# A change to a kernel

A Trainium2 kernel in raw Bass. Each change is traced through the code before it is run; then its result is given, and at the end why.

## The inputs

From the reference program:

~~~python
D_MODEL = 1024
BATCH = 1
SEQ = 512
DEPTH = 2
GRID_W = 64
CTX_LEN = 256
NORM_EPS = 1e-6
SSM_HEADS = 16
SSM_HEAD_DIM = 64
SSM_INNER = SSM_HEADS * SSM_HEAD_DIM
SSM_STATE = 128
SSM_GROUPS = 2
SSM_GN = SSM_GROUPS * SSM_STATE
SSM_XBC = SSM_INNER + 2 * SSM_GN
SSM_PROJ = SSM_INNER + SSM_XBC + 2 * SSM_HEADS
SSM_CONV_W = 5
SSD_CHUNK = 128
DT_MIN = 0.001
DT_MAX = 0.1
NA_HEADS = 16
NA_HEAD_DIM = 64
NA_INNER = NA_HEADS * NA_HEAD_DIM
NA_ROWS = 8
NA_COLS = 16
AB_PROJ = SSM_PROJ + 3 * NA_INNER
AB_OUT = SSM_INNER + NA_INNER
GQA_HEADS = 16
GQA_KV_HEADS = 4
GQA_HEAD_DIM = 64
GQA_Q = GQA_HEADS * GQA_HEAD_DIM
GQA_KV = GQA_KV_HEADS * GQA_HEAD_DIM
GQA_PROJ = GQA_Q + 2 * GQA_KV
Q_BLOCK = 128
ROPE_THETA = 10000.0
N_EXPERTS = 32
N_GROUPS = 8
EXPERTS_PER_GROUP = N_EXPERTS // N_GROUPS
TOP_K = 2
D_EXPERT = 512
MOE_BLOCK = 128
kernel_name = "hybrid_ssd_natten_gqa_moe_prefix_dit"
~~~

The reference program's inputs, by name, type and shape:

~~~text
x: float32 [1, 512, 1024]
c: float32 [1, 1024]
ctx: float32 [1, 256, 1024]
c_ctx: float32 [1024]
w_mod: float32 [2, 1024, 6144]
b_mod: float32 [2, 6144]
norm1_g: float32 [2, 1024]
norm2_g: float32 [2, 1024]
final_g: float32 [1024]
ab_w_in: float32 [1, 1024, 5664]
ab_w_out: float32 [1, 2048, 1024]
ssm_conv_w: float32 [1, 5, 1536]
ssm_conv_b: float32 [1, 1536]
ssm_A_log: float32 [1, 2, 16]
ssm_dt_bias: float32 [1, 2, 16]
ssm_D: float32 [1, 16]
ssm_norm_g: float32 [1, 1024]
na_rpb: float32 [1, 16, 15, 31]
gqa_w_in: float32 [1, 1024, 1536]
gqa_w_out: float32 [1, 1024, 1024]
gqa_q_norm: float32 [1, 64]
gqa_k_norm: float32 [1, 64]
router_w: float32 [1024, 32]
router_bias: float32 [32]
moe_w_gate: float32 [2, 32, 1024, 512]
moe_w_up: float32 [2, 32, 1024, 512]
moe_w_down: float32 [2, 32, 512, 1024]
~~~

## The kernel

This version passes the check below. Parts that the changes do not touch are left out, as marked.

~~~python
from contextlib import ExitStack, contextmanager
import concourse.bass as bass
from concourse import mybir
F32 = mybir.dt.float32
F32R = mybir.dt.float32r
BF16 = mybir.dt.bfloat16
I32 = mybir.dt.int32
ALU = mybir.AluOpType
ACT = mybir.ActivationFunctionType
AX = mybir.AxisListType
P = 128
D = 1024
KD = D // P
N_LAT, N_CTX = 512, 256
LT, CT = N_LAT // P, N_CTX // P
NT = LT + CT
TOK = N_LAT + N_CTX
EPS = 1e-6
HEADS, HD = 16, 64
XBC = 1536
O_Z, O_XBC, O_DT, O_Q, O_K, O_V = 0, 1024, 2560, 2592, 3616, 4640
GRID = 64
NEG = -1.0e30
NE, NG, EPG, DE = 32, 8, 4, 512
CAP = TOK
BLK = 128
MOD = 6 * D
C_IDENT, C_ONES, C_TRIF, C_TRIB, C_TRIS, C_NEGF, C_NEGB = [i * P for i in range(7)]
# ... lines 29 to 38 left out
CONV_W = N_LAT + 4 + N_CTX
RAW_W = CONV_W + 4
class Chain:
    def __init__(self, eng, sem):
        self.eng, self.sem, self.n = eng, sem, 0
    def __call__(self, ins):
        ins.then_inc(self.sem, 1)
        self.n += 1
        self.eng.wait_ge(self.sem, self.n)
class Kernel:
    def __init__(self, nc, ctx, io):
        self.nc, self.ctx, self.io = nc, ctx, io
        self.n_sems, self.stage_sems, self.old_sems = 0, [], []
        self.passed = nc.alloc_semaphore("loop_wait_passed")
        self.base = (nc.sbuf_base + 31) // 32 * 32
        self.at = 0
        def region(name, n):
            self.at += n
            return ctx.enter_context(nc.sbuf_tensor(name, [P, n], F32))[:, :]
# ... lines 58 to 63 stand in the diff
        self.r2, self.r3 = self.r23[:, 0:NT * D], self.r23[:, NT * D:]
        self.const = region("const", C_END)
        self.negb = region("negb", TOK)
        self.identb = region("identb", P // 2)
        self.misc_at = self.at
        self.misc = region("misc", MISC)
        self.ps = ctx.enter_context(nc.psum_tensor("ps", [P, 8, 512], F32))
# ... lines 71 to 74 left out
        self.xT = self.xt_r.rearrange("p (k t) -> p k t", k=KD)
        dram = nc.dram_tensor
        self.mods = dram("mods", (2, 2 * MOD), F32).ap()
        self.rpb_flat = dram("rpb_flat", (1, HEADS * 15 * 31 + 128), F32).ap()
        self.rows = dram("rows", (TOK, D), F32).ap()
        self.slots = dram("slots", (NE * CAP, 2), I32).ap()
        self.pairs = dram("pairs", (2 * TOK, D), F32).ap()
    def overlay(self, name, start, n, dtype=F32):
        return self.nc.alloc_sbuf_tensor_at(name, [P, n], dtype, offset=self.base + 4 * start)[:, :]
    def sem(self, name):
        self.n_sems += 1
        s = self.nc.alloc_semaphore(f"{name}_{self.n_sems}")
        self.stage_sems.append(s)
        return s
    @contextmanager
    def stage(self):
        if self.old_sems:
            self.nc.clear_and_free_semaphores(self.old_sems)
        self.old_sems, self.stage_sems = self.stage_sems, []
        with self.nc.Block() as block:
            yield block
# ... lines 96 to 98 left out
def load_stage(k):
    nc, io = k.nc, k.io
# ... lines 101 to 104 left out
    with k.stage() as block:
# ... lines 106 to 119 left out
        def _(dve):
            dve.memset(pad, 0.0).then_inc(zeroed, 1)
            dve.wait_ge(const_in, 16)
            dve.tensor_copy(k.identb.bitcast(BF16), k.ident)
            negb = k.negb.bitcast(BF16).rearrange("p (g t l) -> p g t l", g=2, t=NT)
            for g, col in enumerate((C_NEGF, C_NEGB)):
                for t in range(NT):
# ... lines 127 to 190 stand in the diff
    shifts = scratch[:, 2 * D:4 * D].rearrange("p (c d) -> p c d", c=2)
    g = scratch[:, 4 * D:5 * D] if mod else gains[:, 0, :]
    xn = scratch[:, 5 * D:7 * D].rearrange("p (s d) -> p s d", s=2)
    junk = scratch[:, 7 * D:8 * D]
    stat = k.misc[:, 0:3 * NT].rearrange("p (a t) -> p a t", a=3)
    dst = rows_out if rows_out is not None else out
    with k.stage() as block:
        @block.sync
        def _(sp):
            sp.dma_start(g, g_row.to_broadcast([P, D])).then_inc(g_in, 16)
            if mod:
                for cond in range(2):
                    sp.dma_start(gains[:, cond, :], k.mod_row(cond, mod[0], mod[1])).then_inc(mod_in, 16)
                    sp.dma_start(shifts[:, cond, :], k.mod_row(cond, mod[0], mod[2])).then_inc(mod_in, 16)
            if prefetch:
                prefetch(sp)
            if dst is not None:
                for i, t in enumerate(tiles):
                    sp.wait_ge(rows_ready, i + 1)
                    sp.dma_start(dst[t * P:(t + 1) * P, :], xn[:, i % 2, :]).then_inc(stored[i % 2], 16)
                for s in range(2):
                    sp.wait_ge(stored[s], 16 * (T // 2))
        @block.scalar
        def _(act):
            link = Chain(act, squared)
# ... lines 216 to 230 stand in the diff
                for cond in range(2):
                    dve.scalar_tensor_tensor(out=gains[:, cond, :], in0=gains[:, cond, :], scalar=1.0, in1=g,
                                             op0=ALU.add, op1=ALU.mult).then_inc(gain_ready, 1)
            dve.wait_ge(root, 1)
            dve.reciprocal(stat[:, 2, 0:T], stat[:, 1, 0:T]).then_inc(rooted, 1)
            dve.wait_ge(rooted, 1)
            if mod:
                dve.wait_ge(gain_ready, 2)
# ... lines 239 to 245 stand in the diff
                last = dve.scalar_tensor_tensor(out=xn[:, i % 2, :], in0=src(t), scalar=stat[:, 2, i:i + 1],
                                                in1=gains[:, cond, :], op0=ALU.mult, op1=ALU.mult)
                if mod:
# ... lines 249 to 340 stand in the diff
        at += n
        return rest[:, at - n:at]
    v["conv"] = part(2 * CONV_W).rearrange("p (s n) -> p s n", s=2)
# ... lines 344 to 364 left out
    for nm in ("dt", "adt", "nac", "eac", "etot", "wst", "u0", "u1"):
        v[nm] = small(NT * 32).rearrange("p (t n) -> p t n", t=NT)
# ... lines 367 to 381 stand in the diff
    par_in, par_T, par_ok = k.sem("conv_par_in"), k.sem("conv_par_T"), k.sem("conv_par_ready")
    bc_in, sel_in = k.sem("ssd_bc_in"), k.sem("sel_in")
    padded, conved, silued, chain = k.sem("pads_zeroed"), k.sem("conved"), k.sem("silued"), k.sem("conv_chain")
    turned, copied = k.sem("xs_turned"), k.sem("xs_copied")
# ... lines 386 to 389 left out
    raw, conv = v["raw"], v["conv"]
# ... lines 391 to 409 left out
        def _(pool):
            for c0 in (0, 2 + N_LAT, RAW_W - 2):
                pad = pool.memset(raw[:, :, c0:c0 + (4 if c0 == 2 + N_LAT else 2)], 0.0)
                pad.then_inc(padded, 1)
# ... lines 414 to 528 left out
    yprod, y_ok, chain = k.sem("ydiag_prod"), k.sem("ydiag_taken"), k.sem("ydiag_chain")
    raw = v["raw"]
# ... lines 531 to 590 left out
            def take(h):
                dve.wait_ge(yprod, h + 1)
                dve.scalar_tensor_tensor(out=y4[:, :, h, :], in0=xs4[:, :, h, :], scalar=v["bc"][:, 64 + h:65 + h],
                                         in1=k.ps[:, 4 + h % 2, 0:NT * HD].rearrange("p (t n) -> p t n", t=NT),
                                         op0=ALU.mult, op1=ALU.add).then_inc(y_ok, 1)
# ... lines 596 to 607 left out
def ssd_states_stage(k, v):
    nc = k.nc
    weighted, off_prod, st_prod = k.sem("x_weighted"), k.sem("yoff_prod"), k.sem("state_prod")
    state_ok, y_ok, chain = k.sem("state_ready"), k.sem("yoff_taken"), k.sem("state_chain")
    raw, S, xw, yo = v["raw"], v["state"], v["xw"], v["yo"]
    order = [[LT, LT + 1] + list(range(LT)), [LT + 1, LT] + list(range(LT))[::-1]]
# ... lines 614 to 622 left out
    with k.stage() as block:
# ... lines 624 to 641 left out
        def _(pool):
            for n, (i, d) in enumerate(steps):
                t = order[d][i]
                if i < NT - 1:
                    if i > 0:
                        pool.wait_ge(st_prod, n - 1)
                    pool.tensor_tensor(heads(xw[:, d, :]), heads(v["xs"][:, t, :]), per_head(v["wst"], t, d),
                                       ALU.mult).then_inc(weighted, 1)
        @block.vector
        def _(dve):
            link = Chain(dve, chain)
            for n, (i, d) in enumerate(steps):
# ... lines 654 to 658 left out
                if i < NT - 1:
                    dve.wait_ge(st_prod, n + 1)
                    if i == 0:
                        dve.tensor_copy(S[:, d, :], st_ps(d)).then_inc(state_ok, 1)
                    else:
# ... lines 664 to 677 stand in the diff
    with k.stage() as block:
        @block.vector
        def _(dve):
            for t in range(0, NT, 2):
                dve.tensor_tensor(v["y"][:, t, :], v["y"][:, t, :], z[:, t, :], ALU.mult)
        @block.gpsimd
# ... lines 684 to 706 stand in the diff
def attention_stage(k, name, qT, kT, vv, oT, n_ctx_units, bias, pt, pt_ctx):
# ... lines 708 to 712 left out
    pv_done, o_ok, chain = k.sem(f"{name}_pv"), k.sem(f"{name}_o_taken"), k.sem(f"{name}_chain")
# ... lines 714 to 716 left out
    bias_in = [k.sem(f"{name}_bias_in{s}") for s in range(2)]
    bias_ok = k.sem(f"{name}_bias_masked")
    groups = []
# ... lines 720 to 730 left out
    with k.stage() as block:
# ... lines 732 to 810 left out
        def _(dve):
# ... lines 812 to 840 left out
            def take(i):
                h, is_ctx, _ = groups[i]
                a, b = (N_LAT, N_LAT + N_CTX) if is_ctx else (0, N_LAT)
                r = (h % 2) * HD
                dve.wait_ge(pv_done, i + 1)
# ... lines 846 to 853 stand in the diff
                    maximum(n)
                if 1 <= n <= N:
                    normalise(n - 1)
# ... lines 857 to 876 stand in the diff
    load_gates.count = 16 * conds
    def evacuate(which, eng, j, ps, link):
        t, n = where[j]
# ... lines 880 to 886 stand in the diff
    logit, sig, chain = k.sem("logits"), k.sem("sigmoid"), k.sem("route_chain")
    mask_ok, ranked, dest_ok = k.sem("choice_mask"), k.sem("ranks"), k.sem("slots_known")
    fill_ok, filled, put, idx_in = k.sem("fill_made"), k.sem("table_filled"), k.sem("slots_put"), k.sem("slots_in")
    at = 0
    def part(*shape):
# ... lines 892 to 902 left out
    rw = part(KD, NE)
    rb = part(NE)
    s, sb, prod = part(T, NE), part(T, NE), part(T, NE)
# ... lines 906 to 910 left out
    M = part(T, NE)
# ... lines 912 to 922 left out
        def _(sp):
            sp.dma_start(rw, io["router_w"].rearrange("(k p) e -> p k e", p=P)).then_inc(rw_in, 16)
            sp.dma_start(rb, io["router_bias"].rearrange("(a e) -> a e", a=1).to_broadcast([P, NE])).then_inc(rb_in, 16)
            sp.wait_ge(fill_ok, 2)
            sp.dma_start(k.slots.rearrange("(p n) w -> p n w", p=P), fill).then_inc(filled, 16)
            sp.wait_ge(put, 2 * T * 16)
            sp.dma_start(r["idxs"], k.slots.rearrange("(e c) w -> c e w", c=CAP)[0:P]).then_inc(idx_in, 16)
            sp.wait_ge(idx_in, 16)
# ... lines 931 to 958 left out
        def _(act):
            act.wait_ge(logit, 1)
            act.activation(s, k.ps[:, 7, 0:T * NE].rearrange("p (t e) -> p t e", t=T), ACT.Sigmoid).then_inc(sig, 1)
# ... lines 962 to 1017 left out
    W = KD * DE
    raw = k.overlay("expert_raw", k.results_at, 3 * W)
    parts = k.overlay("expert_parts", k.big_at, 6 * W, F32R)
# ... lines 1021 to 1023 left out
    for i, (nm, kk) in enumerate((("wg", KD), ("wu", KD), ("wd", DE // P))):
# ... lines 1025 to 1034 left out
    r["xT"] = [[tiles(turned, (2 * s + j) * D, KD, P) for j in range(2)] for s in range(2)]
    hidden = k.overlay("expert_hidden_T", k.big_at + 6 * W + 2 * D, 2 * DE, F32R)
    r["hT"] = [tiles(hidden, j * DE, DE // P, P) for j in range(2)]
    plain = k.overlay("more_rows_T", k.big_at, D + 2 * DE)
    r["more_xT"], r["more_hT"], r["more_sg"] = tiles(plain, 0, KD, P), tiles(plain, D, DE // P, P), plain[:, D + DE:]
    r["w_in"] = {n: [k.nc.alloc_semaphore(f"{n}{p}_in_{k.n_sems}") for p in range(2)] for n in KINDS}
    r["gate"] = k.xt_r[:, 4 * D:6 * D].rearrange("p (c d) -> p c d", c=2)
    return r
KINDS = ("wg", "wu", "wd")
def load_piece(k, layer, r, eng, n, p, e):
    src = k.io[{"wg": "moe_w_gate", "wu": "moe_w_up", "wd": "moe_w_down"}[n]]
# ... lines 1046 to 1050 left out
def split_products(pe, out, stat, move, first=True, last=True):
    for i, (a, b) in enumerate(THREE):
        mm = pe.matmul(out, stat[a], move[b], start=(first and i == 0), stop=(last and i == 2))
    return mm
# ... lines 1055 to 1078 left out
    hi_ok = {n: k.sem(f"{n}_high") for n in KINDS}
    lo_ok = {n: k.sem(f"{n}_low") for n in KINDS}
    used = {n: k.sem(f"{n}_prod") for n in KINDS}
    x_in, y_out = k.sem("rows_in"), k.sem("pair_rows_out")
    x_turned, xhi_ok, xT_ok, silu_ok, hid_ok = (k.sem("rows_T"), k.sem("rows_T_high"), k.sem("rows_T_low"),
                                                k.sem("gate_silu"), k.sem("hidden"))
# ... lines 1085 to 1094 left out
        k.stage_sems += [s for n in KINDS for s in r["w_in"][n]]
# ... lines 1096 to 1181 left out
            def high(n, p, e):
                act.wait_ge(r["w_in"][n][p], 16 * (e + 1))
                wait_from(act, used[n], 2 * e - 1 + p)
                act.activation(piece(r[n + "_hi"], p), piece(r[n], p), ACT.Copy).then_inc(hi_ok[n], 1)
# ... lines 1186 to 1221 left out
            def low(n, p, e):
                dve.wait_ge(hi_ok[n], 2 * e + 1 + p)
                dve.tensor_tensor(piece(r[n + "_lo"], p), piece(r[n], p), piece(r[n + "_hi"], p).bitcast(F32),
                                  ALU.subtract).then_inc(lo_ok[n], 1)
            def low_rows_T(s, e):
                dve.wait_ge(xhi_ok, e + 1)
                dve.tensor_tensor(r["xT"][s][1], x_ps, r["xT"][s][0].bitcast(F32), ALU.subtract).then_inc(xT_ok, 1)
# ... lines 1229 to 1252 left out
    nc, io = k.nc, k.io
    w_in, idx_in, x_in, y_out = k.sem("more_w_in"), k.sem("more_idx_in"), k.sem("more_rows_in"), k.sem("more_pairs_out")
    gu_done, d_done, x_turned, xT_ok = k.sem("more_gu"), k.sem("more_down"), k.sem("more_rows_T"), k.sem("more_rows_T_copied")
    silu_ok, hid_ok, h_turned, hT_ok, y_ok = (k.sem("more_silu"), k.sem("more_hidden"), k.sem("more_hidden_T"),
                                              k.sem("more_hidden_T_copied"), k.sem("more_y"))
    J = T * P // BLK - 1
    wg, wu, wd, yo, hid, xb, idx = [r[n] for n in ("wg", "wu", "wd", "yo", "hid", "xb")] + [r["idx"][0]]
    xT, hT, sg = r["more_xT"], r["more_hT"], r["more_sg"]
# ... lines 1261 to 1278 left out
        def _(pool):
            more = pool.value_load(r["more"][0:1, 0:1], min_val=0, max_val=1)
            with pool.If(more > 0):
                for n in blocks(pool):
                    wait_alone(k, pool, idx_in, 16 * n)
                    gather_rows(k, pool, xb, idx).then_inc(x_in, 16)
                    wait_alone(k, pool, y_ok, n)
                    scatter_rows(k, pool, T, yo, idx).then_inc(y_out, 16)
                    wait_alone(k, pool, y_out, 16 * n)
# ... lines 1288 to 1331 left out
        def _(dve):
            more = dve.value_load(r["more"][0:1, 0:1], min_val=0, max_val=1)
            with dve.If(more > 0):
                for n in blocks(dve):
                    dve.wait_ge(silu_ok, n)
                    dve.tensor_tensor(hid, sg, k.ps[:, 1, :], ALU.mult).then_inc(hid_ok, 1)
                    dve.wait_ge(d_done, n)
                    dve.tensor_copy(yo, k.ps[:, 2:4, :].rearrange("p a n -> p (a n)")).then_inc(y_ok, 1)
def combine_stage(k, layer, T, r):
    nc = k.nc
    gate_in, chain, done = k.sem("moe_gate_in"), k.sem("combine_chain"), k.sem("combined")
# ... lines 1343 to 1345 left out
    with k.stage() as block:
        @block.sync
        def _(sp):
            for cond in range(conds):
                sp.dma_start(r["gate"][:, cond, :], k.mod_row(cond, layer, 5)).then_inc(gate_in, 16)
            for t in range(T):
                if t >= 2:
                    sp.wait_ge(done, t - 1)
                for c in range(2):
                    sp.dma_start(buf[:, t % 2, c, :], k.pairs[(c * T + t) * P:(c * T + t + 1) * P, :])\
                        .then_inc(y_in[t % 2], 16)
        @block.vector
        def _(dve):
            link = Chain(dve, chain)
            dve.wait_ge(gate_in, 16 * conds)
            for t in range(T):
# ... lines 1362 to 1366 left out
                link(dve.tensor_tensor(a, a, r["gate"][:, 0 if t < LT else 1, :], ALU.mult))
                dve.tensor_tensor(k.h[:, t, :], k.h[:, t, :], a, ALU.add).then_inc(done, 1)
def moe(k, layer, T, xT_scratch):
# ... lines 1370 to 1374 left out
    norm_stage(k, lambda t: k.h[:, t, :], range(T), k.io["norm2_g"][layer:layer + 1, :], (layer, 4, 3), k.xT,
               k.rw[:, 0:8 * D], rows_out=k.rows, prefetch=first_expert)
    router_stage(k, T, r)
# ... lines 1378 to 1391 stand in the diff
    KV = 4
    H2 = HD // 2
    g_in, tab, chain, sq, root = k.sem("qk_gain_in"), k.sem("rope_tables"), k.sem("rope_chain"), k.sem("qk_squared"), k.sem("qk_root")
    q_ok, k_ok, v_ok, turned, copied = k.sem("q_roped"), k.sem("k_roped"), k.sem("v_doubled"), k.sem("qk_T"), k.sem("qk_T_copied")
    q, kv = g["q"], g["kv"]
# ... lines 1397 to 1400 left out
    at = 128 + 8 * LT * H2
    sq_q = g["small"][:, at:at + LT * HEADS].rearrange("p (t h) -> p t h", t=LT)
    sq_k = g["small"][:, at + 64:at + 64 + NT * KV].rearrange("p (t h) -> p t h", t=NT)
    tmp = g["tmp"]
# ... lines 1405 to 1408 left out
    with k.stage() as block:
        @block.sync
        def _(sp):
            sp.dma_start(gains[:, 0, :], io["gqa_q_norm"].to_broadcast([P, HD])).then_inc(g_in, 16)
            sp.dma_start(gains[:, 1, :], io["gqa_k_norm"].to_broadcast([P, HD])).then_inc(g_in, 16)
# ... lines 1414 to 1432 left out
        def _(pool):
            vh = kv[:, :, KV * HD:2 * KV * HD].rearrange("p t (h n) -> p t h n", n=HD)
            for c in range(2):
                for t in range(NT):
                    op = pool.tensor_copy(g["vd"][:, t, :, c * HD:(c + 1) * HD], vh[:, t])
            op.then_inc(v_ok, 1)
# ... lines 1439 to 1476 left out
        def _(pe):
            for i in range(LT + NT):
                if i >= 2:
                    pe.wait_ge(copied, i - 1)
# ... lines 1481 to 1484 left out
                else:
                    t = i - NT
                    pe.wait_ge(q_ok, t + 1)
                    for c in range(KD):
                        tr = pe.transpose(k.ps[:, 2 * (i % 2) + c // 4, (c % 4) * P:(c % 4 + 1) * P],
# ... lines 1490 to 1510 stand in the diff
    pt_ctx = k.rw[:, 20224:20224 + 4 * N_CTX].rearrange("p (s k t) -> p s k t", s=2, k=CT)
    def rows_of(ap, h, a, b):
        r = (h % 2) * HD
# ... lines 1514 to 1544 stand in the diff
        load_stage(k)
        modulation_stage(k)
# ... lines 1547 to 1573 left out
    for col, f in ((C_COS, np.cos), (C_SIN, np.sin)):
# ... lines 1575 to 1583 left out
def kernel(**inputs):
# ... lines 1585 to 1589 left out
    arrays, io = {}, {}
    const, sel = shape_constants()
    for name, a in [(n, inputs[n]) for n in _INS] + [("const", const), ("sel", sel)]:
        a = _np.ascontiguousarray(a)
        arrays[f"in_{name}_dram"] = a
        io[name] = nc.dram_tensor(f"in_{name}_dram", a.shape, _mybir.dt.from_np(a.dtype), kind="ExternalInput").ap()
# ... lines 1596 to 1600 left out
~~~

## The check

Each version is built for the chip and then run in the instruction-level simulator with its race detector on. The run must end, and the outputs must be finite and agree with the reference within bounds. A version can fail by a data race, a semaphore race, a deadlock, NaN or inf, wrong values, a read of memory that it has not written, or a refusal by the build. The simulator fills memory that was never written with NaN and refuses most reads of bytes that still belong to an earlier tile.

## Change 1, to the kernel above

~~~diff
--- before.py
+++ after.py
@@ -58,6 +58,7 @@
         self.h = region("stream", NT * D).rearrange("p (t d) -> p t d", t=NT)
         self.big_at = self.at
         self.xt_r = region("xt", NT * D)
+        self.work_at = self.at
         self.rw = region("work", 21600)
         self.results_at = self.at
         self.r23 = region("results", 2 * NT * D)
@@ -127,64 +128,62 @@
                     dve.tensor_copy(negb[:, g, t, :], k.const[:, col:col + P])
 def modulation_stage(k):
     nc, io = k.nc, k.io
-    cond_in, cond_T, cond_ready = k.sem("cond_in"), k.sem("cond_T"), k.sem("cond_ready")
-    bias_in, prod_done, added, stored = k.sem("bmod_in"), k.sem("mod_prod"), k.sem("mod_added"), k.sem("mods_out")
-    SLOTS, CH = 4, 512
-    w_in = [k.sem(f"wmod_in{s}") for s in range(SLOTS)]
-    n_chunks = 2 * MOD // CH
+    cond_in, cond_T, silu_ok, hi_ok = k.sem("cond_in"), k.sem("cond_T"), k.sem("cond_silu"), k.sem("cond_high")
+    CH = 512
     c_rows = k.misc[0:16, 0:P]
     c_cols = k.misc[:, P:P + 16]
-    wring = k.rw[:, 0:SLOTS * KD * CH].rearrange("p (s k n) -> p s k n", s=SLOTS, k=KD)
-    row = k.r23[0:2, :]
+    parts = k.overlay("cond_parts", k.misc_at + 2 * P, 32, F32R)
+    c_hi, c_lo = parts[:, 0:16], parts[:, 16:32]
     with k.stage() as block:
         @block.sync
         def _(sp):
             sp.dma_start(c_rows[0:8, :], io["c"].rearrange("a (k p) -> (a k) p", p=P)).then_inc(cond_in, 16)
             sp.dma_start(c_rows[8:16, :], io["c_ctx"].rearrange("(k p) -> k p", p=P)).then_inc(cond_in, 16)
-            for cond in range(2):
-                sp.dma_start(row[cond:cond + 1, :],
-                             io["b_mod"].rearrange("(a l) n -> a (l n)", a=1)).then_inc(bias_in, 16)
-            for j in range(n_chunks):
-                layer, c0 = divmod(j * CH, MOD)
-                if j >= SLOTS:
-                    sp.wait_ge(prod_done, j - SLOTS + 1)
-                sp.dma_start(wring[:, j % SLOTS],
-                             io["w_mod"][layer, :, c0:c0 + CH].rearrange("(k p) n -> p k n", p=P))\
-                    .then_inc(w_in[j % SLOTS], 16)
-            sp.wait_ge(added, n_chunks)
-            sp.dma_start(k.mods, row).then_inc(stored, 16)
-            sp.wait_ge(stored, 16)
-        @block.scalar
-        def _(act):
-            act.wait_ge(cond_T, 1)
-            act.activation(c_cols, k.ps[:, 7, 0:16], ACT.Silu).then_inc(cond_ready, 1)
         @block.tensor
         def _(pe):
             pe.wait_ge(cond_in, 32)
             pe.transpose(k.ps[:, 7, 0:16], c_rows, k.ident[0:16, 0:16]).then_inc(cond_T, 1)
-            pe.wait_ge(cond_ready, 1)
-            for j in range(n_chunks):
-                pe.wait_ge(w_in[j % SLOTS], 16 * (j // SLOTS + 1))
-                if j >= 4:
-                    pe.wait_ge(added, j - 3)
-                for kk in range(KD):
-                    mm = pe.matmul(k.ps[0:2, j % 4, :], c_cols[:, kk:16:8], wring[:, j % SLOTS, kk, :],
-                                   start=(kk == 0), stop=(kk == KD - 1))
-                mm.then_inc(prod_done, 1)
+        @block.scalar
+        def _(act):
+            act.wait_ge(cond_T, 1)
+            act.activation(c_cols, k.ps[:, 7, 0:16], ACT.Silu).then_inc(silu_ok, 1)
+            act.wait_ge(silu_ok, 1)
+            act.activation(c_hi, c_cols, ACT.Copy).then_inc(hi_ok, 1)
         @block.vector
         def _(dve):
-            dve.wait_ge(bias_in, 32)
-            for j in range(n_chunks):
-                dve.wait_ge(prod_done, j + 1)
-                part = row[:, j * CH:(j + 1) * CH]
-                dve.tensor_tensor(part, k.ps[0:2, j % 4, :], part, ALU.add).then_inc(added, 1)
-def norm_stage(k, src, tiles, g_row, mod, xT, scratch, rows_out=None, out=None, prefetch=None):
+            dve.wait_ge(hi_ok, 1)
+            dve.tensor_tensor(c_lo, c_cols, c_hi.bitcast(F32), ALU.subtract)
+    row = k.r23[0:2, :]
+    stored = k.nc.alloc_semaphore("mods_out")
+    def load_bias(sp, sem):
+        for cond in range(2):
+            sp.dma_start(row[cond:cond + 1, :], io["b_mod"].rearrange("(a l) n -> a (l n)", a=1)).then_inc(sem, 16)
+    load_bias.count = 32
+    def operands(kk, w):
+        return (c_hi[:, kk:16:8], c_lo[:, kk:16:8]), w
+    groups = []
+    for j in range(2 * MOD // CH):
+        layer, c0 = divmod(j * CH, MOD)
+        groups.append((pieces_of(io["w_mod"][layer], c0, CH, 4), [([2, CH], operands, "v")]))
+    def store(sp):
+        sp.dma_start(k.mods, row).then_inc(stored, 16)
+        sp.wait_ge(stored, 16)
+    def evacuate(which, eng, j, ps, link):
+        part = row[:, j * CH:(j + 1) * CH]
+        return eng.tensor_tensor(part, ps, part, ALU.add)
+    product_stage(k, "mod", groups, rings(k, "mod", k.work_at, 4, k.work_at + 8192, 3), evacuate, load_bias, store)
+def norm_stage(k, src, tiles, g_row, mod, xT, scratch, rows_out=None, out=None, prefetch=None,
+               split=None):
     nc = k.nc
     T = len(tiles)
     g_in, mod_in = k.sem("gain_in"), k.sem("mod_in")
     squared, root, rooted = k.sem("squared"), k.sem("root"), k.sem("rstd")
     rows_ready, gain_ready, chain = k.sem("rows_ready"), k.sem("gain_ready"), k.sem("norm_chain")
     turned, copied = k.sem("turned"), k.sem("turned_copied")
+    hi_ok, lo_ok = k.sem("turned_high"), k.sem("turned_low")
+    turning = xT is not None or split is not None
+    def turned_ps(i):
+        return k.ps[:, 2 * (i % 2):2 * (i % 2) + 2, :].rearrange("p a (b c) -> p (a b) c", c=P)
     stored = [k.sem(f"rows_stored{s}") for s in range(2)]
     nr = 2 if mod else 1
     gains = scratch[:, 0:nr * D].rearrange("p (c d) -> p c d", c=nr)
@@ -216,15 +215,23 @@
             for i, t in enumerate(tiles):
                 link(act.activation(junk, src(t), ACT.Square, accum_out=stat[:, 0, i:i + 1]))
             act.activation(stat[:, 1, 0:T], stat[:, 0, 0:T], ACT.Sqrt, bias=k.eps, scale=1.0 / D).then_inc(root, 1)
-            if xT is not None:
+            if turning:
                 for i, t in enumerate(tiles):
                     act.wait_ge(turned, i + 1)
-                    act.activation(xT[:, :, t * P:(t + 1) * P],
-                                   k.ps[:, 2 * (i % 2):2 * (i % 2) + 2, :].rearrange("p a (b c) -> p (a b) c", c=P),
-                                   ACT.Copy).then_inc(copied, 1)
+                    if xT is not None:
+                        act.activation(xT[:, :, t * P:(t + 1) * P], turned_ps(i), ACT.Copy).then_inc(copied, 1)
+                    if split:
+                        if xT is not None:
+                            act.wait_ge(copied, i + 1)
+                        act.activation(split[0][:, :, t * P:(t + 1) * P], turned_ps(i), ACT.Copy).then_inc(hi_ok, 1)
         @block.vector
         def _(dve):
             link = Chain(dve, chain)
+            def low(i):
+                t = tiles[i]
+                dve.wait_ge(hi_ok, i + 1)
+                dve.tensor_tensor(split[1][:, :, t * P:(t + 1) * P], turned_ps(i),
+                                  split[0][:, :, t * P:(t + 1) * P].bitcast(F32), ALU.subtract).then_inc(lo_ok, 1)
             dve.wait_ge(g_in, 16)
             if mod:
                 dve.wait_ge(mod_in, 64)
@@ -239,7 +246,7 @@
             for i, t in enumerate(tiles):
                 cond = (0 if t < LT else 1) if mod else 0
                 if i >= 2:
-                    if xT is not None:
+                    if turning:
                         dve.wait_ge(turned, i - 1)
                     if dst is not None:
                         dve.wait_ge(stored[i % 2], 16 * (i // 2))
@@ -249,92 +256,153 @@
                     link(last)
                     last = dve.tensor_tensor(xn[:, i % 2, :], xn[:, i % 2, :], shifts[:, cond, :], ALU.add)
                 last.then_inc(rows_ready, 1)
-        if xT is not None:
+                if split and i >= 1:
+                    low(i - 1)
+            if split:
+                low(T - 1)
+        if turning:
             @block.tensor
             def _(pe):
                 for i in range(T):
                     pe.wait_ge(rows_ready, i + 1)
                     if i >= 2:
-                        pe.wait_ge(copied, i - 1)
+                        if xT is not None:
+                            pe.wait_ge(copied, i - 1)
+                        if split:
+                            pe.wait_ge(lo_ok, i - 1)
                     for kk in range(KD):
                         tr = pe.transpose(k.ps[:, 2 * (i % 2) + kk // 4, (kk % 4) * P:(kk % 4 + 1) * P],
                                           xn[:, i % 2, kk * P:(kk + 1) * P], k.ident)
                     tr.then_inc(turned, 1)
-def product_stage(k, name, chunks, ring, jobs, evacuate, extra=None):
-    nc = k.nc
-    R = len(ring)
+def product_stage(k, name, groups, ring, evacuate, extra=None, finish=None):
+    raw_ring, high_ring, low_ring = ring
+    R, S = len(raw_ring), len(high_ring)
     w_in = [k.sem(f"{name}_w_in{s}") for s in range(R)]
+    hi_ok, lo_ok, used = k.sem(f"{name}_w_high"), k.sem(f"{name}_w_low"), k.sem(f"{name}_w_used")
     prod = k.sem(f"{name}_prod")
     taken = {"v": k.sem(f"{name}_taken_v"), "s": k.sem(f"{name}_taken_s")}
     chain = k.sem(f"{name}_chain")
     extra_in = k.sem(f"{name}_extra_in")
-    last_use = [max(j for j, job in enumerate(jobs) if c in job[0]) for c in range(len(chunks))]
-    order = [sum(1 for job in jobs[:j + 1] if job[3] == jobs[j][3]) for j in range(len(jobs))]
-    def slot(c):
-        kk, n = chunks[c].shape[1], chunks[c].shape[2]
-        return ring[c % R][:, 0:kk * n].rearrange("p (k n) -> p k n", k=kk)
+    jobs = [job for _, js in groups for job in js]
+    order = [sum(1 for job in jobs[:j + 1] if job[2] == jobs[j][2]) for j in range(len(jobs))]
+    pieces, runs = [], []
+    first_job = 0
+    for ps, js in groups:
+        for i, piece in enumerate(ps):
+            runs.append((len(pieces), i == 0, i == len(ps) - 1, range(first_job, first_job + len(js))))
+            pieces.append(piece)
+        first_job += len(js)
+    def slot(slots, c):
+        _, kk, n = pieces[c][0].shape
+        return slots[c % len(slots)][:, 0:kk * n].rearrange("p (k n) -> p k n", k=kk)
+    def bank(j):
+        (m, n), _, _ = jobs[j]
+        return k.ps[0:m, j % 8, 0:n]
+    def free_slot(eng, c):
+        if c >= S:
+            _, _, last, js = runs[c - S]
+            if last:
+                eng.wait_ge(prod, js[-1] + 1)
+            else:
+                eng.wait_ge(used, sum(1 for run in runs[:c - S + 1] if not run[2]))
+    def split_and_take(which, eng, split):
+        link = Chain(eng, chain)
+        for c in range(min(S, len(pieces))):
+            split(c)
+        for c, _, last, js in runs:
+            for j in js:
+                if last and jobs[j][2] == which:
+                    eng.wait_ge(prod, j + 1)
+                    evacuate(which, eng, j, bank(j), link).then_inc(taken[which], 1)
+            if c + S < len(pieces):
+                split(c + S)
     with k.stage() as block:
         @block.sync
         def _(sp):
-            n_extra = extra(sp, extra_in) if extra else 0
-            for c, src in enumerate(chunks):
+            for c, (src, _) in enumerate(pieces):
                 if c >= R:
-                    sp.wait_ge(prod, max(last_use[:c - R + 1]) + 1)
-                sp.dma_start(slot(c), src).then_inc(w_in[c % R], 16)
+                    sp.wait_ge(lo_ok, c - R + 1)
+                sp.dma_start(slot(raw_ring, c), src).then_inc(w_in[c % R], 16)
+                if c == 0 and extra:
+                    extra(sp, extra_in)
+            if finish:
+                for which in taken:
+                    if any(job[2] == which for job in jobs):
+                        sp.wait_ge(taken[which], sum(1 for job in jobs if job[2] == which))
+                finish(sp)
         @block.tensor
         def _(pe):
-            for j, (used, shape, operands, _) in enumerate(jobs):
-                for c in used:
-                    pe.wait_ge(w_in[c % R], 16 * (c // R + 1))
-                for i in range(j - 8, j - 7):
-                    if i >= 0:
-                        pe.wait_ge(taken[jobs[i][3]], order[i])
-                pairs = operands([slot(c) for c in used])
-                for i, (lhsT, rhs) in enumerate(pairs):
-                    mm = pe.matmul(k.ps[0:shape[0], j % 8, 0:shape[1]], lhsT, rhs,
-                                   start=(i == 0), stop=(i == len(pairs) - 1))
-                mm.then_inc(prod, 1)
-        def take(which, eng):
-            link = Chain(eng, chain)
-            for j, job in enumerate(jobs):
-                if job[3] == which:
-                    eng.wait_ge(prod, j + 1)
-                    evacuate(which, eng, j, k.ps[0:job[1][0], j % 8, 0:job[1][1]], link)\
-                        .then_inc(taken[which], 1)
+            for c, first, last, js in runs:
+                pe.wait_ge(lo_ok, c + 1)
+                hi, lo = slot(high_ring, c), slot(low_ring, c)
+                for j in js:
+                    if first and j >= 8:
+                        pe.wait_ge(taken[jobs[j - 8][2]], order[j - 8])
+                    for kk in range(hi.shape[1]):
+                        stat, move = jobs[j][1](pieces[c][1] + kk, (hi[:, kk, :], lo[:, kk, :]))
+                        mm = split_products(pe, bank(j), stat, move, first and kk == 0,
+                                            last and kk == hi.shape[1] - 1)
+                    if last:
+                        mm.then_inc(prod, 1)
+                    elif j == js[-1]:
+                        mm.then_inc(used, 1)
         @block.scalar
         def _(act):
-            take("s", act)
+            def high(c):
+                act.wait_ge(w_in[c % R], 16 * (c // R + 1))
+                free_slot(act, c)
+                act.activation(slot(high_ring, c), slot(raw_ring, c), ACT.Copy).then_inc(hi_ok, 1)
+            split_and_take("s", act, high)
         @block.vector
         def _(dve):
             if extra:
                 dve.wait_ge(extra_in, extra.count)
-            take("v", dve)
+            def low(c):
+                dve.wait_ge(hi_ok, c + 1)
+                dve.tensor_tensor(slot(low_ring, c), slot(raw_ring, c), slot(high_ring, c).bitcast(F32),
+                                  ALU.subtract).then_inc(lo_ok, 1)
+            split_and_take("v", dve, low)
+def rings(k, name, raw_at, n_raw, split_at, n_split, size=2048):
+    raw = k.overlay(f"{name}_raw", raw_at, n_raw * size)
+    parts = k.overlay(f"{name}_parts", split_at, 2 * n_split * size, F32R)
+    return ([raw[:, s * size:(s + 1) * size] for s in range(n_raw)],
+            [parts[:, 2 * s * size:(2 * s + 1) * size] for s in range(n_split)],
+            [parts[:, (2 * s + 1) * size:(2 * s + 2) * size] for s in range(n_split)])
+def split_views(k, name, hi_at, lo_at, n):
+    return tuple(k.overlay(f"{name}_{part}", at, KD * n, F32R).rearrange("p (k t) -> p k t", k=KD)
+                 for part, at in (("high", hi_at), ("low", lo_at)))
 def copy_out(which, eng, dst, src, scale=None):
     if which == "s":
         return eng.activation(dst, src, ACT.Copy, scale=1.0 if scale is None else scale)
     if scale is None:
         return eng.tensor_copy(dst, src)
     return eng.tensor_scalar(dst, src, scale, None, ALU.mult)
-def weight_chunk(w, col, n):
-    return w[:, col:col + n].rearrange("(k p) n -> p k n", p=P)
-def channel_major_jobs(k, chunk, n_tiles, jobs, dsts, dst_of):
+def pieces_of(w, col, n, depth):
+    return [(w[a * P:(a + depth) * P, col:col + n].rearrange("(k p) n -> p k n", p=P), a)
+            for a in range(0, w.shape[0] // P, depth)]
+def channel_major_group(x, pieces, n_tiles, groups, dsts, dst_of):
+    jobs = []
     for ct in range(n_tiles):
         for part, (a, b) in enumerate(((0, N_LAT), (N_LAT, TOK))):
-            def operands(w, ct=ct, a=a, b=b):
-                return [(w[0][:, kk, ct * P:(ct + 1) * P], k.xT[:, kk, a:b]) for kk in range(KD)]
-            jobs.append(([chunk], [P, b - a], operands, "vs"[len(jobs) % 2]))
+            def operands(kk, w, ct=ct, a=a, b=b):
+                return [part_[:, ct * P:(ct + 1) * P] for part_ in w], [x_[:, kk, a:b] for x_ in x]
+            jobs.append(([P, b - a], operands, "vs"[len(jobs) % 2]))
             dsts.append(dst_of(ct, part, a, b))
-def token_major_jobs(k, chunk, n, tiles, jobs, dsts, dst_of, engine=None):
+    groups.append((pieces, jobs))
+def token_major_group(x, pieces, n, tiles, groups, dsts, dst_of, engine=None):
+    jobs = []
     for t in tiles:
-        def operands(w, t=t):
-            return [(k.xT[:, kk, t * P:(t + 1) * P], w[0][:, kk, 0:n]) for kk in range(KD)]
-        jobs.append(([chunk], [P, n], operands, engine or "vs"[len(jobs) % 2]))
+        def operands(kk, w, t=t):
+            return [x_[:, kk, t * P:(t + 1) * P] for x_ in x], w
+        jobs.append(([P, n], operands, engine or "vs"[len(jobs) % 2]))
         dsts.append(dst_of(t))
+    groups.append((pieces, jobs))
 def ssd_views(k):
     v = {}
     v["raw"] = k.rw[:, 0:12 * RAW_W].rearrange("p (c n) -> p c n", c=12)
     rest = k.rw[:, 12 * RAW_W:]
-    v["ring"] = [rest[:, s * 4096:(s + 1) * 4096] for s in range(3)]
+    rest_at = k.work_at + 12 * RAW_W
+    v["ring"] = rings(k, "xbc", rest_at, 2, rest_at + 4096, 2)
     at = 0
     def part(n):
         nonlocal at
@@ -367,15 +435,14 @@
     v["rowf"] = small(TOK)[0:16, :]
     v["rowb"] = small(TOK)[0:16, :]
     return v
-def ssd_project_stage(k, v):
+def ssd_project_stage(k, v, x):
     w = k.io["ab_w_in"][0]
-    chunks = [weight_chunk(w, O_XBC + i * 512, 512) for i in range(3)] + [weight_chunk(w, O_DT, 32)]
-    jobs, dsts = [], []
-    for c in range(3):
-        channel_major_jobs(k, c, 4, jobs, dsts,
-                           lambda ct, part, a, b, c=c: v["raw"][:, 4 * c + ct, 2 + a + 4 * part:2 + b + 4 * part])
-    token_major_jobs(k, 3, 32, range(NT), jobs, dsts, lambda t: v["dt"][:, t, :])
-    product_stage(k, "xbc", chunks, v["ring"], jobs,
+    groups, dsts = [], []
+    for c in range(6):
+        channel_major_group(x, pieces_of(w, O_XBC + c * 256, 256, KD), 2, groups, dsts,
+                            lambda ct, part, a, b, c=c: v["raw"][:, 2 * c + ct, 2 + a + 4 * part:2 + b + 4 * part])
+    token_major_group(x, pieces_of(w, O_DT, 32, KD), 32, range(NT), groups, dsts, lambda t: v["dt"][:, t, :])
+    product_stage(k, "xbc", groups, v["ring"],
                   lambda which, eng, j, ps, link: copy_out(which, eng, dsts[j], ps))
 def conv_stage(k, v):
     nc, io = k.nc, k.io
@@ -664,14 +731,27 @@
                         link(dve.tensor_tensor(heads(S[:, d, :]), heads(S[:, d, :]), per_head(v["etot"], t, d),
                                                ALU.mult))
                         dve.tensor_tensor(S[:, d, :], S[:, d, :], st_ps(d), ALU.add).then_inc(state_ok, 1)
-def gate_stage(k, v):
+def split_stage(k, plain, parts):
+    hi_ok = k.sem("split_high")
+    with k.stage() as block:
+        @block.scalar
+        def _(act):
+            for kk in range(0, KD, 2):
+                act.activation(parts[0][:, kk:kk + 2, :], plain[:, kk:kk + 2, :], ACT.Copy).then_inc(hi_ok, 1)
+        @block.vector
+        def _(dve):
+            for kk in range(0, KD, 2):
+                dve.wait_ge(hi_ok, kk // 2 + 1)
+                dve.tensor_tensor(parts[1][:, kk:kk + 2, :], plain[:, kk:kk + 2, :],
+                                  parts[0][:, kk:kk + 2, :].bitcast(F32), ALU.subtract)
+def gate_stage(k, v, x):
     w = k.io["ab_w_in"][0]
-    chunks = [weight_chunk(w, O_Z + i * 512, 512) for i in range(2)]
-    jobs, dsts = [], []
+    groups, dsts = [], []
     for c in range(2):
-        token_major_jobs(k, c, 512, range(NT), jobs, dsts, lambda t, c=c: (t, c), engine="s")
+        token_major_group(x, pieces_of(w, O_Z + c * 512, 512, 4), 512, range(NT), groups, dsts, lambda t, c=c: (t, c),
+                          engine="s")
     z = k.rw[:, 0:6144].rearrange("p (t n) -> p t n", t=NT)
-    product_stage(k, "z", chunks, v["ring"], jobs,
+    product_stage(k, "z", groups, rings(k, "z", k.work_at + 6144, 3, k.work_at + 12288, 2),
                   lambda which, eng, j, ps, link: eng.activation(
                       z[:, dsts[j][0], dsts[j][1] * 512:(dsts[j][1] + 1) * 512], ps, ACT.Silu))
     nc = k.nc
@@ -684,23 +764,22 @@
         def _(pool):
             for t in range(1, NT, 2):
                 pool.tensor_tensor(v["y"][:, t, :], v["y"][:, t, :], z[:, t, :], ALU.mult)
-def na_project_stage(k, n):
+def na_project_stage(k, n, x):
     w = k.io["ab_w_in"][0]
-    chunks = [weight_chunk(w, o + i * 512, 512) for o in (O_Q, O_K, O_V) for i in range(2)]
-    jobs, dsts = [], []
-    for c in range(4):
-        dst = n["qT"] if c < 2 else n["kT"]
-        channel_major_jobs(k, c, 4, jobs, dsts,
-                           lambda ct, part, a, b, c=c, dst=dst: (dst[:, 4 * (c % 2) + ct, a:b], c < 2, c < 2 and part == 0))
-    for c in range(4, 6):
-        token_major_jobs(k, c, 512, range(NT), jobs, dsts,
-                         lambda t, c=c: (n["v"][:, t, (c - 4) * 512:(c - 3) * 512], False, False))
+    groups, dsts = [], []
+    for c in range(8):
+        dst = n["qT"] if c < 4 else n["kT"]
+        channel_major_group(x, pieces_of(w, O_Q + c * 256, 256, 4), 2, groups, dsts,
+                            lambda ct, part, a, b, c=c, dst=dst: (dst[:, 2 * (c % 4) + ct, a:b], c < 4, c < 4 and part == 0))
+    for c in range(2):
+        token_major_group(x, pieces_of(w, O_V + c * 512, 512, 2), 512, range(NT), groups, dsts,
+                          lambda t, c=c: (n["v"][:, t, c * 512:(c + 1) * 512], False, False))
     def evacuate(which, eng, j, ps, link):
         dst, is_q, latent_q = dsts[j]
         if latent_q:
             dst, ps = backwards(dst), ps.rearrange("p (u t) -> p u t", t=P)
         return copy_out(which, eng, dst, ps, HD ** -0.5 if is_q else None)
-    product_stage(k, "naqkv", chunks, n["ring"], jobs, evacuate)
+    product_stage(k, "naqkv", groups, n["ring"], evacuate)
 def backwards(ap):
     (ps, pn), (step, n) = ap.ap
     return bass.AP(ap.tensor, ap.offset + (P - 1) * step, [[ps, pn], [P * step, n // P], [-step, P]])
@@ -846,8 +925,10 @@
                 src = k.ps[r:r + HD, 6 + i % 2, 0:b - a]
                 if bias is not None and not is_ctx:
                     src = backwards(src)
-                dve.tensor_copy(oT[r:r + HD, h // 2, a:b].rearrange("p (u t) -> p u t", t=P),
-                                src if len(src.shape) == 3 else src.rearrange("p (u t) -> p u t", t=P)).then_inc(o_ok, 1)
+                src = src if len(src.shape) == 3 else src.rearrange("p (u t) -> p u t", t=P)
+                hi, lo = [x[r:r + HD, h // 2, a:b].rearrange("p (u t) -> p u t", t=P) for x in oT]
+                link(dve.tensor_copy(hi, src))
+                dve.tensor_tensor(lo, src, hi.bitcast(F32), ALU.subtract).then_inc(o_ok, 1)
             i = 0
             for n in range(N + 5):
                 if n < N:
@@ -857,20 +938,13 @@
                 while i < len(groups) and groups[i][2] <= n - 4:
                     take(i)
                     i += 1
-def output_stage(k, name, w, lhs_tiles, tiles, layer, ring, scratch):
-    n_half = w.shape[0] // (KD * P)
+def output_stage(k, name, w, x, tiles, layer, ring):
     conds = 2 if len(tiles) > LT else 1
-    chunks = [w[a * D:(a + 1) * D, n * 512:(n + 1) * 512].rearrange("(k p) n -> p k n", p=P)
-              for n in range(2) for a in range(n_half)]
-    gate = scratch[:, 0:2 * D].rearrange("p (c d) -> p c d", c=2)
-    tmp = scratch[:, 2 * D:2 * D + 1024].rearrange("p (s n) -> p s n", s=2)
-    jobs, where = [], []
+    gate = k.misc[:, 0:2 * D].rearrange("p (c d) -> p c d", c=2)
+    tmp = k.misc[:, 2 * D:2 * D + 1024].rearrange("p (s n) -> p s n", s=2)
+    groups, where = [], []
     for n in range(2):
-        for t in tiles:
-            def operands(ws, t=t):
-                return [(lhs_tiles(a * KD + kk, t), ws[a][:, kk, :]) for a in range(n_half) for kk in range(KD)]
-            jobs.append(([n * n_half + a for a in range(n_half)], [P, 512], operands, "v"))
-            where.append((t, n))
+        token_major_group(x, pieces_of(w, n * 512, 512, 4), 512, tiles, groups, where, lambda t, n=n: (t, n), engine="v")
     def load_gates(sp, sem):
         for cond in range(conds):
             sp.dma_start(gate[:, cond, :], k.mod_row(cond, layer, 2)).then_inc(sem, 16)
@@ -880,7 +954,7 @@
         cols = slice(n * 512, (n + 1) * 512)
         link(eng.tensor_tensor(tmp[:, j % 2, :], ps, gate[:, 0 if t < LT else 1, cols], ALU.mult))
         return eng.tensor_tensor(k.h[:, t, cols], k.h[:, t, cols], tmp[:, j % 2, :], ALU.add)
-    product_stage(k, name, chunks, ring, jobs, evacuate, load_gates)
+    product_stage(k, name, groups, ring, evacuate, load_gates)
 def router_stage(k, T, r):
     nc, io = k.nc, k.io
     rw_in, rb_in = k.sem("router_w_in"), k.sem("router_b_in")
@@ -1378,14 +1452,14 @@
     experts_stage(k, layer, T, r)
     more_blocks_stage(k, layer, T, r)
     combine_stage(k, layer, T, r)
-def gqa_project_stage(k, g):
+def gqa_project_stage(k, g, x):
     w = k.io["gqa_w_in"][0]
-    chunks = [weight_chunk(w, i * 512, 512) for i in range(3)]
-    jobs, dsts = [], []
+    groups, dsts = [], []
     for c in range(2):
-        token_major_jobs(k, c, 512, range(LT), jobs, dsts, lambda t, c=c: g["q"][:, t, c * 512:(c + 1) * 512])
-    token_major_jobs(k, 2, 512, range(NT), jobs, dsts, lambda t: g["kv"][:, t, :])
-    product_stage(k, "gqkv", chunks, g["ring"], jobs,
+        token_major_group(x, pieces_of(w, c * 512, 512, 4), 512, range(LT), groups, dsts,
+                          lambda t, c=c: g["q"][:, t, c * 512:(c + 1) * 512])
+    token_major_group(x, pieces_of(w, 1024, 512, 4), 512, range(NT), groups, dsts, lambda t: g["kv"][:, t, :])
+    product_stage(k, "gqkv", groups, g["ring"],
                   lambda which, eng, j, ps, link: copy_out(which, eng, dsts[j], ps))
 def gqa_rope_stage(k, g):
     nc, io = k.nc, k.io
@@ -1490,21 +1564,27 @@
                                           q[:, t, c * P:(c + 1) * P], k.ident)
                 tr.then_inc(turned, 1)
 def layer_even(k):
-    norm_stage(k, lambda t: k.h[:, t, :], range(NT), k.io["norm1_g"][0:1, :], (0, 1, 0), k.xT, k.rw[:, 0:8 * D])
+    W, R2, R3 = k.work_at, k.results_at, k.results_at + NT * D
+    x = split_views(k, "xbc_x", R2, R3, TOK)
+    norm_stage(k, lambda t: k.h[:, t, :], range(NT), k.io["norm1_g"][0:1, :], (0, 1, 0), k.xT, k.rw[:, 0:8 * D], split=x)
     v = ssd_views(k)
-    ssd_project_stage(k, v)
+    ssd_project_stage(k, v, x)
     conv_stage(k, v)
     ssd_diagonal_stage(k, v)
     ssd_states_stage(k, v)
-    gate_stage(k, v)
-    yT = k.r2.rearrange("p (c t) -> p c t", c=KD)
-    norm_stage(k, lambda t: v["y"][:, t, :], range(NT), k.io["ssm_norm_g"][0:1, :], None, yT, k.rw[:, 9312:9312 + 8 * D])
+    x = split_views(k, "x", R2, k.big_at, TOK)
+    split_stage(k, k.xT, x)
+    gate_stage(k, v, x)
+    y = split_views(k, "ssd_y", W, W + NT * D, TOK)
+    norm_stage(k, lambda t: v["y"][:, t, :], range(NT), k.io["ssm_norm_g"][0:1, :], None, None, k.rw[:, 12288:12288 + 8 * D],
+               split=y)
+    output_stage(k, "about_ssd", k.io["ab_w_out"][0, 0:D], y, range(NT), 0, rings(k, "about_ssd", R3, 3, W + 2 * NT * D, 2))
     n = {"qT": k.rw[:, 0:6144].rearrange("p (c t) -> p c t", c=KD),
-         "v": k.rw[:, 6144:12288].rearrange("p (t n) -> p t n", t=NT),
-         "kT": k.r3.rearrange("p (c t) -> p c t", c=KD),
-         "ring": [k.rw[:, 12288 + s * 4096:12288 + (s + 1) * 4096] for s in range(2)]}
-    na_project_stage(k, n)
-    oT = k.rw[:, 12288:18432].rearrange("p (c t) -> p c t", c=KD)
+         "kT": k.rw[:, 6144:12288].rearrange("p (c t) -> p c t", c=KD),
+         "v": k.rw[:, 12288:18432].rearrange("p (t n) -> p t n", t=NT),
+         "ring": rings(k, "naqkv", W + 18432, 3, R3, 3, 1024)}
+    na_project_stage(k, n, x)
+    oT = split_views(k, "na_o", R2, R3, TOK)
     bias = {"tile": k.rw[:, 18432:18432 + 2 * 14 * GRID].rearrange("p (s r c) -> p s r c", s=2, r=14),
             "mask": k.const[:, C_NAMASK:C_NAMASK + GRID]}
     pt = k.xt_r.rearrange("p (s k t) -> p s k t", s=2, k=NT)
@@ -1514,31 +1594,32 @@
         return ap[r:r + HD, h // 2, a:b]
     attention_stage(k, "na", lambda h, u: rows_of(n["qT"], h, u * P, (u + 1) * P), lambda h, a, b: rows_of(n["kT"], h, a, b),
                     lambda h, kt: n["v"][:, kt, (h // 2) * P:(h // 2 + 1) * P], oT, CT, bias, pt, pt_ctx)
-    output_stage(k, "about", k.io["ab_w_out"][0],
-                 lambda kk, t: (yT if kk < KD else oT)[:, kk % KD, t * P:(t + 1) * P], range(NT), 0,
-                 [k.rw[:, s * 4096:(s + 1) * 4096] for s in range(3)], k.xt_r)
+    output_stage(k, "about_na", k.io["ab_w_out"][0, D:2 * D], oT, range(NT), 0, rings(k, "about_na", W, 4, W + 8192, 3))
 def layer_odd(k):
-    norm_stage(k, lambda t: k.h[:, t, :], range(NT), k.io["norm1_g"][1:2, :], (1, 1, 0), k.xT, k.rw[:, 0:8 * D])
+    W = k.work_at
+    x = split_views(k, "gqa_x", k.big_at, W, TOK)
+    norm_stage(k, lambda t: k.h[:, t, :], range(NT), k.io["norm1_g"][1:2, :], (1, 1, 0), None, k.rw[:, 6144:6144 + 8 * D],
+               split=x)
     g = {"q": k.r2[:, 0:4096].rearrange("p (t n) -> p t n", t=LT),
          "kv": k.r3[:, 0:3072].rearrange("p (t n) -> p t n", t=NT),
-         "ring": [k.rw[:, 9312 + s * 4096:9312 + (s + 1) * 4096] for s in range(3)],
+         "ring": rings(k, "gqkv", W + 6144, 3, W + 12288, 2),
          "small": k.misc,
          "kd": k.rw[:, 0:3072].rearrange("p (t h n) -> p t h n", t=NT, h=4),
          "vd": k.rw[:, 3072:6144].rearrange("p (t h n) -> p t h n", t=NT, h=4),
          "qT": k.rw[:, 6144:10240].rearrange("p (c t) -> p c t", c=KD),
          "kT": k.rw[:, 10240:13312].rearrange("p (c t) -> p c t", c=4),
          "tmp": k.rw[:, 13312:21600]}
-    gqa_project_stage(k, g)
+    gqa_project_stage(k, g, x)
     gqa_rope_stage(k, g)
-    oT = k.rw[:, 13312:17408].rearrange("p (c t) -> p c t", c=KD)
+    oT = split_views(k, "gqa_o", W + 13312, W + 17408, N_LAT)
     pt = k.xt_r.rearrange("p (s k t) -> p s k t", s=2, k=NT)
     def half(h):
         return slice((h % 2) * HD, (h % 2) * HD + HD)
     attention_stage(k, "gqa", lambda h, u: g["qT"][half(h), h // 2, u * P:(u + 1) * P],
                     lambda h, a, b: g["kT"][half(h), h // 4, a:b], lambda h, kt: g["vd"][:, kt, h // 4, :],
                     oT, 0, None, pt, None)
-    output_stage(k, "gqaout", k.io["gqa_w_out"][0], lambda kk, t: oT[:, kk, t * P:(t + 1) * P], range(LT), 1,
-                 [k.rw[:, s * 4096:(s + 1) * 4096] for s in range(3)], k.xt_r)
+    output_stage(k, "gqaout", k.io["gqa_w_out"][0], oT, range(LT), 1,
+                 rings(k, "gqaout", W, 2, W + 4096, 2))
 def build(nc, io):
     with ExitStack() as ctx:
         k = Kernel(nc, ctx, io)
~~~

### Trace

1. Hunks in order.
- Kernel: new `work_at`.
- modulation: a block makes `c_hi`/`c_lo` (misc words 256 to 287), then `product_stage` fills `row` in `r23`.
- norm: `split`, `hi_ok`, `lo_ok`, `turned_ps` (banks 0 to 3).
- product_stage: raw/high/low rings, `hi_ok`, `lo_ok`, `used`, `prod`, `taken`, banks j % 8.
- Helpers: `rings`, `split_views`, `pieces_of`, two group makers.
- SSD, gate, na and gqa projections use groups; `split_stage` is new.
- attention: `take` writes two parts.
- output: gate and tmp move to `k.misc`; the even layer calls it twice.
- Layers: new overlay maps.

2. modulation, first block. PE transposes after `cond_in` 32; ACT waits `cond_T`, writes `c_cols`, waits its own `silu_ok`, writes `c_hi`, increments `hi_ok`. DVE reads `c_cols` and `c_hi` after `hi_ok`; the silu is behind it because ACT waited `silu_ok` first. `c_cols` is misc 128 to 143, the parts 256 to 287: disjoint. `c_lo` carries no increment, but its reader, PE, is in the next block; the passing `load_stage` and `gate_stage` likewise hand results over at a block end. How Block joins engines is not printed.

3. Does `c_hi[:, kk:16:8]` pick the right columns? Row kk of `c_rows` is chunk kk of `c`, row 8+kk that of `c_ctx`, so two columns, output [2, 512]. `operands` returns (stat pair, w pair), the order `split_products(pe, out, stat, move, ...)` takes. Both parts are written through F32R views and multiplied with F32R weights. A two-column stationary in F32R with step 8 is new; the Trainium skill states no rule against it, which is not the same as permission, so a small refusal risk stays.

4. product_stage, mod: 24 groups, pieces a = 0 and 4, so 48 pieces, R = 4, S = 3. `slot` needs 4*512 = 2048, the ring size.
- c = 0: SP loads raw 0, then both bias rows. ACT waits `w_in[0]` 16, writes high 0, `hi_ok` 1. DVE, past `extra_in` 32, writes low 0, `lo_ok` 1. PE runs job 0 with start at kk 0, no stop; `used` 1.
- c = 1: PE finishes job 0; `prod` 1.
- c = 3 on ACT: `runs[0]` is not last, so it waits `used` 1. c = 4: `runs[1]` is last, waits `prod` 1. c = 47: `runs[44]` is not last; among the first 45 runs, 23 even ones count, and PE gives `used` 23 at c = 44. Counts agree.

5. Can a slot be overwritten early? Raw slot c % R: SP waits `lo_ok` c-R+1, after DVE read it and, through `hi_ok`, after ACT read it. High slot: ACT's `free_slot` follows PE's use, which followed `lo_ok`, hence DVE's read. Low slot: DVE waits `hi_ok` c+1, which ACT reaches only after `free_slot`. All four orders exist through semaphores, not queue order. `w_in` is one semaphore per raw slot and the next load waits for the previous consumer, so no two DMAs share a count in flight.

6. Can it deadlock? Each engine splits 0 to S-1, then per run takes and splits c+S. ACT high(c+S) needs PE's run c; PE's run c needs low(c), issued before either engine's take of run c, and `taken` of job j-8. Groups hold at most 6 jobs, so job j-8 belongs to an earlier group, whose take precedes split(c+S), where the engine waits for run c. With xbc, R = S = 2: raw 2 waits `lo_ok` 1, which DVE gives at once. No cycle.

7. PSUM: a group of 6 accumulates in 6 different banks across pieces, so no `first_mm` clears another open sum in its bank, the hazard the Trainium skill's PSUM page describes. Bank reuse waits `taken[...]`, order[j-8]: job 8 waits for job 0. `finish` waits `taken["v"]` 24 before storing `row`, then waits `stored` 16.

8. norm: tile 0: PE transposes to banks 0,1; ACT copies to xT if given, then high, `hi_ok` 1. DVE at i = 1 issues tile 1's rows, then low(0). Could ACT and DVE meet in a bank? low(0) starts after high(0); ACT's next access is banks 2,3, and banks 0,1 are rewritten only after PE waits `lo_ok` 1 (i = 2). PE waits `copied` too when xT exists. low(i-1) follows `rows_ready` i, so the transpose it depends on can run. The last low(T-1) comes after the loop. `turning` is false for plain outputs, so no wait on `turned` remains there.

9. Even layer memory, `work` 21600 words. First norm: split in R2, R3 (6144 each), scratch in work. xbc ring: start 12*776 = 9312, 4096 raw + 8192 parts, end 21600 exactly. Is `dt` in R2 or R3, where x now lies? `small` is defined in left-out lines. `dt` cannot be in `work`, since the old ring covered it; misc is consistent with the name and with gqa's `"small": k.misc`, but is not proven by the print.

10. split_stage: low lies on `big_at`, which is `xt_r`, in place of `plain`. ACT reads pair kk, `hi_ok`, then DVE reads plain and writes the same words elementwise. High goes to R2; R2 was due to receive `yT` next in the old code, and `y` cannot be in `work` beside the old ring, so R3 holds `y`. gate: z 0 to 6144, raw to 12288, parts to 20480. ssd_y at 0 to 12288, scratch 12288 to 20480. about_ssd: raw on R3 after `y` is turned, parts 12288 to 20480.

11. na: q, k, v reach 18432; raw ring to 21504; parts fill R3; pieces 4*256 and 2*512 are 1024. oT on R2, R3 after x is dead; `pt` takes xt. about_na: 8192 + 12288 = 20480. Both output calls add into `k.h` with the same gate, so the sum is linear. Odd layer: x low 0 to 6144, scratch to 14336; rings to 20480; gqa_o 13312 to 21504; gqaout rings to 12288, clear of it.

12. output scratch in misc needs 2048 + 1024 = 3072 words. MISC is left out; `small` alone takes 8*192 + 2*768 = 3072 there if it is misc, so it fits under that same reading.

13. attention `take`: `link(dve.tensor_copy(hi, src))` waits before `hi` is read; low reads one PSUM and one SBUF operand, legal on VectorE, and `o_ok` comes after both PSUM reads. `link` itself is in left-out lines; `chain` exists for it.

14. Names: the overlays of this change are distinct (cond_parts, xbc_x, x, ssd_y, na_o, gqa_x, gqa_o and eight rings). `chain` would be shared by ACT and DVE, but only output uses `link`, with all jobs "v".

15. Weighing: no printed line leads to a failure. The riskiest new access is ACT rewriting a high slot under PE, closed by `eng.wait_ge(used, ...)` and `eng.wait_ge(prod, js[-1] + 1)`. What remains is unseen size and location of misc and the two-column F32R operand. The forecast is a pass.

Verdict before the run: it passes the check (chance of passing: 77 in 100).

### Result

The version passed the check.

## Why change 1 passed

A near version failed with a data race:

~~~text
PsumBankConflict: PSUM bank conflict (core 0): DVE READ(ps) and the earlier Activation READ(ps) both use PSUM bank 0, partitions 0-31, and nothing orders them: the earlier instruction is Activation instruction #59 and engine DVE is only synchronized with Activation instructions through #58.
Prior Instruction I-1211 : ACT Activation out=[dt.float32@xt_set:[[6144, 128], [768, 8], [1, 128]]] in=[dt.float32@ps_set:[[4096, 128], [1, 1024]], 0, 1, 0] func=ActivationFunctionType.Copy  update:S[turned_copied_31]++1
[cut]
~~~

From that version to this one:

~~~diff
--- before.py
+++ after.py
@@ -219,8 +219,10 @@
                 for i, t in enumerate(tiles):
                     act.wait_ge(turned, i + 1)
-                    if split:
-                        act.activation(split[0][:, :, t * P:(t + 1) * P], turned_ps(i), ACT.Copy).then_inc(hi_ok, 1)
                     if xT is not None:
                         act.activation(xT[:, :, t * P:(t + 1) * P], turned_ps(i), ACT.Copy).then_inc(copied, 1)
+                    if split:
+                        if xT is not None:
+                            act.wait_ge(copied, i + 1)
+                        act.activation(split[0][:, :, t * P:(t + 1) * P], turned_ps(i), ACT.Copy).then_inc(hi_ok, 1)
         @block.vector
         def _(dve):
~~~

The easiest place to break is `norm_stage` when both `xT` and `split` are given, as in `layer_even`'s first call. Each turned tile then sits in one PSUM bank pair (0 and 1 for tile 0) and is read three times: ACT's copy to `xT`, ACT's high copy and DVE's `low`.

`low` waits only on `hi_ok`, so both ACT reads must be finished when `hi_ok` rises. The version issues the `xT` copy first, then `act.wait_ge(copied, i + 1)`, then the high copy that increments `hi_ok`. ACT's next PSUM access is the other pair, and PE waits on `copied` and `lo_ok` before it rewrites a pair.

The near version made the high copy first. Its `hi_ok` released DVE while the `xT` copy was still to come. The message names that copy: it writes `xt_set`, updates `turned_copied_31` and is Activation #59, while DVE is synchronized only through #58, likely the high copy. The DVE instruction is cut off; it is likely `low`.

Deciding rule, from the message and the PSUM page: two engines in one bank and quadrant must be ordered, reads against reads included. On trn2 that page reports `PSUM_COLLISION` and wrong data; this kernel's chip behaviour is not run. The new order without the added wait is also not run.

The trace in hindsight. The forecast was right. Step 8 decided it: it has "ACT copies to xT if given, then high", and ACT's next access in banks 2 and 3, which is the order the near version lacked. It did not quote `act.wait_ge(copied, i + 1)`, and step 15 ranked the high-slot rewrite as riskiest instead.

Steps 9, 10 and 12 rested on left-out lines for where `dt`, `y` and `small` lie, and step 13 for `link`. The pass settles, for the build and the simulator, that those placements work and that the two-column F32R operand of step 3 is accepted; it settles nothing about the chip.

To carry over. When a change adds a second engine's read of a PSUM bank that another engine reads twice, check that the semaphore releasing the new reader is raised only after both earlier reads are complete, since reads against reads conflict too.
